# A change to a kernel

A Trainium2 kernel in Tile. Each change is traced through the code before it is run; then its result is given, and at the end why.

## The inputs

From the reference program:

~~~python
D_MODEL = 2048
BATCH = 1
SEQ = 256
DEPTH = 2
DEC_BATCH = 8
DEC_SEQ = 4
PAST_LEN = 2048
PAGE_SIZE = 128
N_META = 16
CONV_K = 4
CHUNK = 64
MIX_W = D_MODEL
GROUP_W = MIX_W // 4
N_HEADS_GRP = 4
HEAD_V = GROUP_W // N_HEADS_GRP
DN_DK = HEAD_V
GLA_DK = HEAD_V // 2
RET_DK = HEAD_V // 2
GLA_RANK = 16
GLA_TAU = 16
LRU_BLOCKS = N_HEADS_GRP
LRU_C = 8
ROPE_BASE = 10000.0
EPS = 1e-6
DN_QKV_W = 3 * N_HEADS_GRP * DN_DK
IN_SIZES = (DN_QKV_W, N_HEADS_GRP, N_HEADS_GRP, GROUP_W,
            N_HEADS_GRP * GLA_DK, N_HEADS_GRP * GLA_DK, GROUP_W, GLA_RANK,
            N_HEADS_GRP * RET_DK, N_HEADS_GRP * RET_DK, GROUP_W, MIX_W)
IN_W = sum(IN_SIZES)
kernel_name = 'hymba_delta_lru_gla_retention_step'
~~~

The reference program's inputs, by name, type and shape:

~~~text
x_prompt: float32 [1, 256, 2048]
x_sample: float32 [8, 4, 2048]
state_delta: float32 [2, 8, 4, 128, 128]
state_delta_conv: float32 [2, 8, 3, 1536]
state_lru: float32 [2, 8, 512]
state_lru_conv: float32 [2, 8, 3, 512]
state_gla: float32 [2, 8, 4, 64, 128]
state_ret: float32 [2, 8, 4, 64, 128]
meta_tokens: float32 [16, 2048]
norm_w: float32 [2, 2048]
w_in: float32 [2, 2048, 6168]
conv_a: float32 [2, 4, 1536]
a_log: float32 [2, 4]
dt_bias: float32 [2, 4]
norm_a: float32 [2, 128]
conv_b: float32 [2, 4, 512]
conv_b_bias: float32 [2, 512]
lru_wa: float32 [2, 4, 128, 128]
lru_ba: float32 [2, 512]
lru_wx: float32 [2, 4, 128, 128]
lru_bx: float32 [2, 512]
lru_lambda: float32 [2, 512]
gla_w2: float32 [2, 16, 256]
gla_b2: float32 [2, 256]
norm_c: float32 [2, 128]
w_out: float32 [2, 2048, 2048]
final_norm: float32 [2048]
~~~

## The kernel

This version passes the check below. Parts that the changes do not touch are left out, as marked.

~~~python
import math
from contextlib import ExitStack
import numpy as np
import concourse.bass as bass
import concourse.tile as tile
from concourse import mybir
from concourse._compat import with_exitstack
F32 = mybir.dt.float32
F32R = mybir.dt.float32r
U8 = mybir.dt.uint8
AF = mybir.ActivationFunctionType
ALU = mybir.AluOpType
PSUM = bass.MemoryType.PSUM
DRAM = bass.MemoryType.DRAM
L = 2
T = 304
TP = 272
KT = 16
NM = 16
NIN = 49
CH = [(0, 128), (128, 128), (256, 48)]
LEVELS = [64, 32, 16, 8, 4, 2, 1]
LN = {64: 256, 32: 256, 16: 256, 8: 272, 4: 272, 2: 304, 1: 304}
MLEV = [16, 8, 4, 2, 1]
def tile_order():
    o = [("small", 0)]
    def mat(m):
        for p in range(2):
            o.extend([(m + "q", p), (m + "k", p), (m + "v", 2 * p), (m + "v", 2 * p + 1)])
# ... lines 30 to 38 left out
KU = 4
HB = 4
RB = 4
NH = KT // KU
NW = 18
NN = 18
NS9 = 5
KEEP = 6
LATE = 19
RETIRE = 32
BACKLOG = 2
QUEUE = 2.5
MARGIN = 0.25
SLACK = 0.4
SLICED = ("levm", "cst", "par", "bufs", "cvo", "o", "xs")
BIG = ("xh", "xl", "xf")
FT = 4
SPARE = 6
GATES = [4, 5, 6, 7, 0, 1, 8, 9, 10, 11, 12, 13, 14, 15, 2, 3]
ORDER = tile_order()
def columns(kind, i):
    if kind == "conv":
        return (128 * i if i < 12 else 1544 + 128 * (i - 12)), 128
    base = {"gq": 2056, "gk": 2312, "gv": 2568, "rq": 3096, "rk": 3352, "rv": 3608, "gate": 4120}[kind]
    return base + 128 * i, 128
PC = {}
_n = 0
for _l in range(L):
    for _k, _w in (("nw", 16), ("cva", 48), ("cvb", 16), ("cbb", 4), ("lba", 4), ("lbx", 4), ("lam", 4),
                   ("na", 1), ("nc", 1), ("glb", 2), ("al", 1), ("dtb", 1)):
        PC[_k, _l] = _n
        _n += _w
PC["fn"] = _n
NPAR = _n + 16
CC = {}
# ... lines 74 to 78 left out
NCST = _n
def seq_of(c, j):
    if c < 2:
        return 0, j
    return (0, j) if j < 16 else (1 + (j - 16) // 4, (j - 16) % 4)
def slot(u, j):
    if j < 16:
        return 32 * (j // 4) + 16 * u + 8 + j % 4
    b, t = (j - 16) // 4, (j - 16) % 4
    return 32 * (b % 4) + 16 * u + 4 * (b // 4) + t
def constants():
    f = np.float32
    c = np.zeros((128, NCST), f)
    def put(name, a):
        c[:, CC[name]:CC[name] + a.shape[1]] = a
    put("id", np.eye(128, dtype=f))
    mask = np.full((128, T), -1e30, f)
    diag = np.zeros((128, T), f)
    lev = np.zeros((128, len(MLEV), T), f)
    lg = np.log(f(1.0) - f(2.0) ** (f(-5.0) - np.arange(4, dtype=f))).astype(f)
    D = np.zeros((128, 4, T), f)
    FS = np.zeros((128, 2, T), f)
    TS = np.zeros((128, 3, 4), f)
# ... lines 102 to 139 left out
        for dst, src, n in ((0, 0, 4), (32, 4, 4), (64, 8, 16)):
# ... lines 141 to 144 left out
    pos = np.concatenate([np.arange(TP), np.tile(2048 + np.arange(4), 8)]).astype(f)
# ... lines 146 to 149 left out
    ret = np.stack([np.concatenate([rot, FS[:, p], D[:, 2 * p], D[:, 2 * p + 1]], 1) for p in range(2)])
# ... lines 151 to 160 left out
class Clocks:
    def __init__(self):
        self.t = dict.fromkeys("PAVGSD", 0.0)
        self.wrote, self.read, self.slot = {}, {}, {}
        self.ready = 0.0
        self.last = ""
    @property
    def pe(self):
        return self.t["P"]
    def key(self, ap):
        n = ap.tensor.name
        n = self.slot.get(n, n)
        if n.split("_")[0] in BIG:
            return n, ap.offset % (KT * T) // T
        return (n, ap.offset) if n.split("_")[0] in SLICED else n
    def seen(self, table, k, kind="-"):
        end, by = table.get(k, (0.0, kind))
        return end if by == kind else end + 0.1
    def free(self, ap):
        k = self.key(ap)
        return max(self.seen(self.wrote, k), self.seen(self.read, k))
    def settled(self, ap):
        return self.seen(self.wrote, self.key(ap)) + SLACK <= self.pe
    def op(self, kind, cost, outs, ins):
# ... lines 185 to 204 left out
        self.ready = max(self.ready, end + MARGIN)
def size(ap):
    n = 1
    for s in ap.shape[1:]:
        n *= s
    return n
def price(kind, name, n, ap, cols):
    if kind == "P":
        rate = 0.0009 if name == "transpose" else 0.00167 if cols is None else 0.000425
# ... lines 214 to 227 left out
class Engine:
    def __init__(self, real, kind, clocks):
        self.real, self.kind, self.clocks = real, kind, clocks
    def __getattr__(self, name):
        f = getattr(self.real, name)
        def call(*a, **k):
            r = f(*a, **k)
            aps = [x for x in a if hasattr(x, "tensor")]
            out = k["out"] if "out" in k else aps.pop(0)
            ins = aps + [v for q, v in k.items() if q != "out" and hasattr(v, "tensor")]
            cols = None if self.kind == "P" else sum(size(x) == 1 for x in ins)
            if self.kind == "P" and ins[0].dtype == F32R:
                cols = 1
            self.clocks.op(self.kind, price(self.kind, name, size(out), out, cols), [out], ins)
            return r
        return call
class Threads:
    def __init__(self, clocks):
        self.live, self.clocks = [], clocks
    def add(self, g, first=False):
        t = [g, self.clocks.ready]
        self.live.insert(0, t) if first else self.live.append(t)
    def poll(self, slack=BACKLOG):
        c = self.clocks
        for t in list(self.live):
            if t[1] > c.pe or max(c.t["A"], c.t["V"]) > c.pe + slack or c.t["S"] > c.pe + QUEUE:
                continue
            c.ready = 0.0
            try:
                next(t[0])
                t[1] = c.ready
            except StopIteration:
                self.live.remove(t)
    def idle(self):
        self.clocks.t["P"] += 0.2
        self.poll()
@with_exitstack
def trunk(ctx: ExitStack, tc: tile.TileContext, I, O):
    nc = tc.nc
    clk = Clocks()
    pe, act, dve, pool, sp = (Engine(e, k, clk) for e, k in ((nc.tensor, "P"), (nc.scalar, "A"), (nc.vector, "V"),
                                                             (nc.gpsimd, "G"), (nc.sync, "S")))
    mul, add, sub = ALU.mult, ALU.add, ALU.subtract
    table = [None]
    SETS = {AF.Exp: ("natural_log_exp_and_others",), AF.Ln: ("natural_log_exp_and_others",),
            AF.Silu: ("silu_and_others",), AF.Sigmoid: ("sigmoid_and_others",),
            AF.Tanh: ("sigmoid_and_others", "silu_and_others")}
    def tables(func):
        want = SETS.get(func)
        if want and table[0] not in want:
            nc.scalar.preload_act_table_set(want[0])
            clk.t["A"] += 1.3
            table[0] = want[0]
    def activ(out, in_, func, **kw):
        tables(func)
        act.activation(out, in_, func, **kw)
    def fetch(out, in_):
        sp.dma_start(out=out, in_=in_)
    def store(out, in_):
        r = clk.ready
        sp.dma_start(out=out, in_=in_)
        clk.ready = r
    def settled(*bs):
        while not all(clk.settled(b) for b in bs):
            yield
    one = ctx.enter_context(tc.tile_pool(name="one", bufs=1))
    wp = ctx.enter_context(tc.tile_pool(name="wp", bufs=3))
    two = ctx.enter_context(tc.tile_pool(name="two", bufs=2))
    pm = ctx.enter_context(tc.tile_pool(name="pm", bufs=2, space=PSUM))
    pb = ctx.enter_context(tc.tile_pool(name="pb", bufs=3, space=PSUM))
    dr = ctx.enter_context(tc.tile_pool(name="dr", bufs=1, space=DRAM))
    ctx.enter_context(tc.manual_schedule())
    cst = one.tile([128, NCST], F32, name="cst")
    par = one.tile([128, NPAR], F32, name="par")
    levm = one.tile([128, len(MLEV), T], U8, name="levm")
    ones = one.tile([128, 128], F32, name="ones")
    eps = one.tile([128, 4], F32, name="eps")
    def C(name, a=0, n=1):
        return cst[:, CC[name] + a:CC[name] + a + n]
    def PA(name, l, a=0, n=1):
        k = PC[name, l] if (name, l) in PC else PC[name]
        return par[:, k + a:k + a + n]
    ident = C("id", 0, 128)
    xh = one.tile([128, KT, T], F32R, name="xh", tag="xh")
    xl = one.tile([128, KT, T], F32R, name="xl")
    rstd = one.tile([128, T], F32, name="rstd")
    ssq = one.tile([128, T], F32, name="ssq")
    bufs = one.tile([128, 16, 24], F32, name="bufs")
    cvo = one.tile([128, 16, 27], F32, name="cvo")
    lst = one.tile([128, L, 4, 8], F32, name="lst")
    lso = one.tile([128, 4, 9], F32, name="lso")
    w2 = one.tile([128, L, 256], F32, name="w2")
    col = one.tile([128, 4, 3, 4], F32, name="col")
    rowt = one.tile([128, T], F32, name="rowt")
    coef = one.tile([128, 1], F32, name="coef")
    nlam = one.tile([128, 8], F32, name="nlam")
    glP = [one.tile([128, T], F32, name=f"glP{p}") for p in range(2)]
    zpad = [one.tile([128, 384], F32, name=f"z{i}") for i in range(2)]
    lx = {k: one.tile([128, 384], F32, name=f"lx{k}") for k in "de"}
    ktb = one.tile([112, 128], F32, name="ktb")
    vtb = one.tile([112, 128], F32, name="vtb")
    els = one.tile([128, 12], F32, name="els")
    tsb = one.tile([128, 4], F32, name="tsb")
    o_dram = dr.tile([128, KT, T], F32, name="o_dram")
    xs_dram = dr.tile([128, KT, T], F32, name="xs_dram")
    scr_rows = [dr.tile([8, T], F32, name=f"rows{l}") for l in range(L)]
    def place(i, dtype):
        return one.tile([128, T], dtype, name=f"m{i}", tag=f"m{i}")
# ... lines 336 to 338 left out
    wides = [[0.0, one.tile([128, 384], F32, name=f"g{i}")] for i in range(NW)]
    narrows = [[0.0, one.tile([128, T], F32, name=f"n{i}")] for i in range(NN)]
    spare, lent = [], {}
    S9s = [[0.0, one.tile([128, 9, 128], F32, name=f"s9_{i}")] for i in range(NS9)]
    at = {"e": 0}
    def lend(old):
        spare.clear()
        lent.clear()
        for i in range(2 * KT):
            b = place(i, F32)
            lent[id(b)] = i // 2
            spare.append([max([clk.pe] + [clk.free(t) for t in old]), b])
    def ripe(q):
        return [x for x in q if x[0] <= clk.pe]
    def choose(wide):
        w = ripe(wides)
        if wide:
            return wides, w
        m = [x for x in ripe(spare) if lent[id(x[1])] >= at["e"] - RETIRE]
        n = ripe(narrows)
        if m and (at["e"] < LATE or not n):
            return spare, sorted(m, key=lambda x: -lent[id(x[1])])
        return (narrows, n) if n else (wides, w if len(w) > KEEP else [])
    def take(n=1, wide=False):
        r = []
        while len(r) < n:
            q, c = choose(wide)
            if c:
                q.remove(c[0])
                r.append(c[0][1])
            else:
                yield
        return r if n > 1 else r[0]
    def take_now(wide=False):
        for _ in range(600):
            q, c = choose(wide)
            if c:
                q.remove(c[0])
                return c[0][1]
            bg.idle()
        raise RuntimeError("no buffer")
    def give(*bs):
        for b in bs:
            q = spare if id(b) in lent else wides if b.shape[1] == 384 else narrows
            q.append([clk.free(b), b])
    def claim(kt):
        i = GATES.index(kt)
        bs = [x for x in ripe(spare) if lent[id(x[1])] == i]
        if len(bs) < 2:
            return False
        for x in bs:
            spare.remove(x)
        mh[kt], ml[kt] = place(2 * i, F32R), place(2 * i + 1, F32R)
        return True
    def take9():
        while not ripe(S9s):
            yield
        x = min(ripe(S9s), key=lambda x: x[0])
        S9s.remove(x)
        return x[1]
    def give9(*bs):
        S9s.extend([clk.free(b), b] for b in bs)
    turn = {}
    def spin(t, tag, n):
        turn[tag] = (turn.get(tag, -1) + 1) % n
        clk.slot[t.tensor.name] = f"{tag}{turn[tag]}"
        return t
    def pt(tag):
        return spin(pb.tile([128, 512], F32, tag=tag, name=tag), tag, 3)
    def pmain():
        return spin(pm.tile([128, 512], F32, tag="main", name="main"), "main", 2)
    units = []
    for l in range(L):
        for ph, n in (("in", NIN), ("out", KT)):
            units += [(l, ph, e, q) for e in range(n) for q in range(NH) if ph == "out" or e or q == 0]
    units[:FT * NH + 1] = [(0, "in", e, q) for q in range(NH) for e in range(1, FT + 1)] + units[:1]
    raws, his, los = {}, {}, {}
    def load(u):
        if u >= len(units):
            return
        l, ph, e, q = units[u]
        raws[u] = spin(wp.tile([128, KU, 128], F32, tag="raw", name="raw", bufs=RB), "raw", RB)
        if ph == "in" and e == 0:
            store(raws[u], I["w_small"][l])
        else:
            store(raws[u], (I["w_in"][l, e - 1] if ph == "in" else I["w_out"][l, e])[:, KU * q:KU * q + KU, :])
    def split(u):
        if u >= len(units):
            return
        r = raws.pop(u)
        if units[u][1] == "in" and units[u][2] == 0:
            his[u] = los[u] = r
            return
        his[u] = spin(wp.tile([128, KU, 128], F32R, tag="hi", name="hi", bufs=HB), "hi", HB)
        los[u] = spin(wp.tile([128, KU, 128], F32R, tag="lo", name="lo", bufs=HB), "lo", HB)
        activ(his[u], r, AF.Copy)
        dve.tensor_sub(los[u], r, his[u].bitcast(F32))
    bg = Threads(clk)
    got = {}
    def need(*keys):
        while not all(k in got and (not hasattr(got[k], "tensor") or clk.settled(got[k])) for k in keys):
            yield
    def x_piece(l, kt, x):
        x_split(l, kt, x)
        squares(kt, x)
    def x_split(l, kt, x):
        nw = PA("nw", l, kt)
        activ(xh[:, kt, :], x, AF.Copy, scale=nw)
        dve.scalar_tensor_tensor(xl[:, kt, :], x, nw, xh[:, kt, :].bitcast(F32), op0=mul, op1=sub)
    def squares(kt, x, sq=None, last=False):
        a = ssq[:, T - x.shape[-1]:]
        if kt == 0:
            activ(a, x, AF.Square)
        else:
            if sq is None:
                sq = spin(two.tile([128, T], F32, tag="sq", name="sq"), "sq", 2)
            sq = sq[:, T - x.shape[-1]:]
            activ(sq, x, AF.Square)
            if last:
                return sq
            pool.tensor_add(a, a, sq)
    def finish_rstd(c0=0, more=None):
        ps = pt("e")
        r = rstd[:, c0:]
        pe.matmul(ps[:, c0:T], ones, ssq[:, c0:], start=True, stop=more is None)
        if more is not None:
            pe.matmul(ps[:, c0:T], ones, more, start=False, stop=True)
        activ(r, ps[:, c0:T], AF.Ln, scale=1.0 / 2048, bias=eps[:, 0:1])
        activ(r, r, AF.Exp, scale=-0.5)
    def seqs(t):
        return t[:, 275:331].rearrange("p (b s) -> p b s", s=7)
    def fours(t):
        return t[:, TP:T].rearrange("p (b s) -> p b s", s=4)
    def evac_conv(l, i, ps):
        ct = spin(two.tile([128, 332], F32, tag="ct", name="ct", bufs=3), "ct", 3)
        out = take_now()
        sv = seqs(ct)
        pool.memset(ct[:, 0:3], 0.0)
        pool.tensor_copy(out=sv[:, :, 0:3], in_=bufs[:, i, :].rearrange("p (b s) -> p b s", s=3))
        dve.tensor_mul(ct[:, 3:275], ps[:, 0:TP], rstd[:, 0:TP])
        dve.tensor_mul(sv[:, :, 3:7], fours(ps), fours(rstd))
        pool.tensor_copy(out=cvo[:, i, 0:3], in_=ct[:, 272:275])
        pool.tensor_copy(out=cvo[:, i, 3:27].rearrange("p (b s) -> p b s", s=3), in_=sv[:, :, 4:7])
        bg.add(conv_taps(l, i, ct, out), first=True)
    def conv_taps(l, i, ct, out):
        yield
        sv = seqs(ct)
        acc = spin(two.tile([128, 332], F32, tag="acc", name="acc"), "acc", 2)
# ... lines 487 to 499 left out
    def evac_plain(key, ps, scale=None, c0=0):
        t = take_now(key[0] in ("gk", "rk"))
        if scale is None:
            dve.tensor_mul(t[:, c0:T], ps[:, c0:T], rstd[:, c0:])
        else:
            dve.scalar_tensor_tensor(t[:, :T], ps[:, :T], scale, rstd, op0=mul, op1=mul)
        got[key] = t
    def rows_thread(l):
# ... lines 508 to 516 left out
        R = slice(0, 64)
# ... lines 518 to 529 left out
        dve.tensor_scalar(a[R, :T], a[R, :T], coef[R, 0:1], None, op0=mul)
        dve.tensor_tensor_scan(rowt[0:4, :], C("rm", 0, T)[0:4], a[0:4, :T], 0.0, op0=mul, op1=add)
        yield
        v = fours(rowt[0:4])
        dve.tensor_sub(b[0:4, 0:32].rearrange("p (b s) -> p b s", s=4),
                       v[:, :, 3:4].to_broadcast([4, 8, 4]), v)
        activ(rowt[32:36, :], a[32:36, :T], AF.Copy)
        for c0, n in ((0, 128), (128, 128), (256, 16)):
            activ(rowt[64:68, c0:c0 + n], rowt[0:4, c0:c0 + n], AF.Identity, scale=-1.0,
                  bias=rowt[0:4, c0 + n - 1:c0 + n])
        yield
        activ(rowt[64:68, TP:T], b[0:4, 0:32], AF.Copy)
        yield
        store(scr_rows[l][0:4, :], rowt[0:4, :])
        store(scr_rows[l][4:8, :], rowt[32:36, :])
        yield
        ps = pt("e")
        for c, (c0, n) in enumerate(CH):
            pe.transpose(ps[:n, 128 * c:128 * c + 96], rowt[0:96, c0:c0 + n], ident[0:96, 0:96])
        for c, (c0, n) in enumerate(CH):
            q = lambda k: ps[:n, 128 * c + 32 * k:128 * c + 32 * k + 4]
# ... lines 551 to 577 left out
    def stash(l, kt, o):
        if at["e"] > RETIRE and len(ripe(narrows)) >= SPARE:
            got["o", l, kt] = o
        else:
            store(o_dram[:, kt, :], o[:, :T])
            give(o)
            got["o", l, kt] = None
    def spots(x, u, rows, src):
        x = x[rows].rearrange("p (j g w) -> p j g w", j=3, g=4)
        src = src[rows, 256:304].rearrange("p (j g t) -> p j g t", j=3, g=4)
        for j, c in ((0, 8), (1, 0), (2, 4)):
            pool.tensor_copy(out=x[:, j, :, 16 * u + c:16 * u + c + 4], in_=src[:, j])
    def reads(tag, x, S9):
        ps = pt(tag)
        for j in (1, 2, 0):
            for g in range(4):
                pe.matmul(ps[32 * g:32 * g + 32, 0:128], x[:, 128 * j + 32 * g:128 * j + 32 * g + 32],
                          S9[:, 4 * j - 3 + g if j else 0, :], start=j == 1, stop=j == 0)
        return ps[:, 0:128]
    def state_update(tag, lhsT, vm, S9):
        k = lhsT.shape[0]
        for p0, n in ((0, 4), (4, 4), (8, 1)):
            ps = pt(tag)
            pe.matmul(ps[:, :128 * n], lhsT, vm[:k, p0:p0 + n, :], start=True, stop=True)
            dve.tensor_add(S9[:, p0:p0 + n, :], S9[:, p0:p0 + n, :],
                           ps[:, :128 * n].rearrange("p (b v) -> p b v", v=128))
            yield
    def spread(vm, v, rows):
        pool.tensor_mul(vm[:rows], v[:rows, None, :].to_broadcast([rows, 9, 128]),
                        C("m9", 0, 9)[:rows, :, None].to_broadcast([rows, 9, 128]))
    def o_norm(tag, l, kt, ot, sq, wcol, scale, bias, lnscale):
        ps = pt(tag)
        pe.matmul(ps[:, :T], ones, sq[:, :T], start=True, stop=True)
        activ(sq[:, :T], ps[:, :T], AF.Ln, scale=scale, bias=bias)
        activ(sq[:, :T], sq[:, :T], AF.Exp, scale=-0.5, bias=lnscale)
        yield
        if wcol is None:
            dve.tensor_mul(ot[:, :T], ot[:, :T], sq[:, :T])
        else:
            dve.scalar_tensor_tensor(ot[:, :T], ot[:, :T], wcol, sq[:, :T], op0=mul, op1=mul)
        yield from settled(ot)
        stash(l, kt, ot)
    LNC = math.log(128.0 ** -0.5)
    def delta_thread(l, p, tag):
        hs = (2 * p, 2 * p + 1)
        yield from need(("rows", l))
        dk = dr.tile([2, 128, 320], F32, tag="dk", name="dk", bufs=4)
        dx = dr.tile([20, 1024], F32, tag="dx", name="dx", bufs=4)
        K, Q, V, KN, VB, KTL, Eb, AT, qe, egl = ({} for _ in range(10))
        yield from need(*[("conv", l, k + h) for h in hs for k in (0, 4, 8)])
        GB = yield from take(2)
        BB = yield from take(2, True)
        yield from settled(scr_rows[l])
        for h in range(2):
            fetch(GB[h][:, :T], scr_rows[l][hs[h]:hs[h] + 1, :].to_broadcast([128, T]))
            fetch(BB[h][:, :T], scr_rows[l][4 + hs[h]:5 + hs[h], :].to_broadcast([128, T]))
            for d, k in ((K, 4), (Q, 0), (V, 8)):
                d[h] = got.pop(("conv", l, k + hs[h]))
                activ(d[h][:, :T], d[h][:, :T], AF.Silu)
            yield
        KN = dict(enumerate((yield from take(2, True))))
# ... lines 639 to 646 left out
            activ(s[h][:, :T], s[h][:, :T], AF.Exp, scale=-0.5)
            pool.memset(KN[h][:, T:384], 0.0)
            yield
        for h in range(2):
            dve.tensor_mul(KN[h][:, :T], K[h][:, :T], s[h][:, :T])
            give(K[h], s[h])
            qe[h] = yield from take()
            activ(qe[h][:, :T], GB[h][:, :T], AF.Exp)
            activ(BB[h][:, :T], BB[h][:, :T], AF.Exp)
            pool.tensor_add(GB[h][:, :T], GB[h][:, :T], C("mask", 0, T))
            yield
        for h in range(2):
            for src, d, k in ((V, VB, 1), (KN, KTL, 3)):
                d[h] = yield from take(1, True)
                ps = pt(tag)
                for c, (c0, n) in enumerate(CH):
                    pe.transpose(ps[:n, 128 * c:128 * c + 128], src[h][:, c0:c0 + n], ident)
                for c, (c0, n) in enumerate(CH):
                    activ(d[h][:n, 128 * c:128 * c + 128], ps[:n, 128 * c:128 * c + 128], AF.Copy,
                          scale=col[:n, k, c, hs[h]:hs[h] + 1])
                if src is V:
                    give(V[h])
                yield
            egl[h] = one.tile([128, 11], F32, tag=f"egl{p}{h}", name="egl")
# ... lines 671 to 674 left out
            for c, (c0, n) in enumerate(CH):
                activ(e[:, c0:c0 + n], GB[h][:, c0:c0 + n], AF.Exp, bias=col[:, 0, c, hs[h]:hs[h] + 1])
            give(GB[h])
            yield
            pool.tensor_mul(BB[h][:, :T], BB[h][:, :T], e[:, :T])
            pool.memset(BB[h][:, T:320], 0.0)
            AT[h] = e
            yield
        BM = BB
        for h in range(2):
            ps1, ps2 = pt(tag), pt(tag)
            for c, (c0, n) in enumerate(CH):
                k = KN[h][:, 128 * c:128 * c + 128]
                pe.matmul(ps1[:, c0:c0 + n], k, KN[h][:, c0:c0 + n], start=True, stop=True)
                pe.matmul(ps2[:, c0:c0 + n], k, Q[h][:, c0:c0 + n], start=True, stop=True)
            dve.tensor_mul(BM[h][:, :T], ps1[:, :T], BM[h][:, :T])
            dve.tensor_mul(AT[h][:, :T], ps2[:, :T], AT[h][:, :T])
            activ(Q[h][:, :T], Q[h][:, :T], AF.Square)
            yield from settled(BM[h])
            store(dk[h], BM[h][:, :320])
        yield from settled(dk[0], dk[1])
        yield
        big = []
        for _ in range(3):
            big.append((yield from take9()))
        fl = [t.rearrange("p a b -> p (a b)") for t in big]
        bk = fl[0][0:80, :1024].rearrange("p (j i) -> p j i", i=32)
        xk = fl[1][0:80, :256].rearrange("p (m i) -> p m i", i=32)
        tk = fl[2][0:80, :256]
        for h in range(2):
            for c in range(3):
                na = 4 if c < 2 else 2
                src = dk[h]
                ap = bass.AP(tensor=src.tensor, offset=src.offset + 128 * c,
                             ap=[[32 * 320 + 32, na], [320, 32], [1, 32]])
                p0 = 10 * h + 4 * c
                sp.dma_start(out=bk[p0:p0 + na], in_=ap)
            clk.ready = 0.0
            yield
        sp.dma_start(out=fl[1][0:80, :256], in_=I["xid"])
        yield
        for r in range(1, 4):
            sp.dma_start(out=fl[0][20 * r:20 * r + 20, :1024], in_=fl[0][0:20, :1024])
        yield
        for j in range(31):
            n, m = 31 - j, j // 4 + 1
            tv = tk[:, :n * m].rearrange("p (m i) -> p m i", m=m)
            pool.tensor_mul(tv, bk[:, j:j + 1, j + 1:32].to_broadcast([80, m, n]),
                            xk[:, 0:m, j:j + 1].to_broadcast([80, m, n]))
            pool.tensor_sub(xk[:, 0:m, j + 1:32], xk[:, 0:m, j + 1:32], tv)
            if j % 3 == 2:
                yield
        yield from settled(fl[1])
        src = dx[0:20]
        for r in range(4):
            store(bass.AP(tensor=src.tensor, offset=src.offset + 32 * r, ap=[[1024, 20], [128, 8], [1, 32]]),
                  xk[20 * r:20 * r + 20])
        give9(*big)
        XB = yield from take(1, True)
        yield from settled(dx)
        xb = XB[:, :192].rearrange("p (h c i) -> p h c i", h=2, c=3)
        xt = XB[:, 192:384].rearrange("p (h c i) -> p h c i", h=2, c=3)
        pool.memset(XB[64:128, 0:192], 0.0)
        for h in range(2):
            src = dx[10 * h:10 * h + 10]
            sp.dma_start(out=xb[:, h, 0:2, :], in_=bass.AP(tensor=src.tensor, offset=src.offset,
                                                          ap=[[32, 128], [4096, 2], [1, 32]]))
            sp.dma_start(out=xb[0:64, h, 2, :], in_=bass.AP(tensor=src.tensor, offset=src.offset + 8192,
                                                            ap=[[32, 64], [1, 32]]))
        UF = dict(enumerate((yield from take(2, True))))
        MS = yield from take(1, True)
        X6 = yield from take()
        x6 = X6[:, :256].rearrange("p (h c i) -> p h c i", h=2, c=2)
        for h in range(2):
            pool.memset(UF[h], 0.0)
        pool.memset(X6[0:64, 0:256], 0.0)
        uf = {h: UF[h].rearrange("p (c i) -> p c i", c=3) for h in range(2)}
        yield
        dve.transpose(out=XB[:, 192:384], in_=XB[:, 0:192])
        for h in range(2):
            for a in range(4):
                nch = 3 if a < 2 else 2
                pool.tensor_copy(out=uf[h][32 * a:32 * a + 32, 0:nch, 32 * a:32 * a + 32],
                                 in_=xb[32 * a:32 * a + 32, h, 0:nch, :])
        yield
        activ(x6[0:32, :, :, 0:32], xt[0:32, :, 0:2, :], AF.Copy)
        activ(x6[32:64, :, :, 32:64], xt[32:64, :, 0:2, :], AF.Copy)
        bm = lambda h, a, b, c, n: BM[h][a:a + n, 128 * c + b:128 * c + b + n]
        ms = MS[:, :128].rearrange("p (h c i) -> p h c i", h=2, c=2)
        ms2 = MS[:, 128:384].rearrange("p (h c i) -> p h c i", h=2, c=2)
# ... lines 765 to 789 left out
        activ(ms2[64:128], va[64:128], AF.Copy)
        give(*BM)
        yield
        pa = pt(tag)
# ... lines 794 to 796 left out
        for h in range(2):
            activ(uf[h][0:64, 0:2, 64:128], va[0:64, h], AF.Copy, scale=-1.0)
        give(MS, XB, X6)
        VN, SS, S9 = {}, {}, {}
        for h in range(2):
            VN[h] = yield from take(1, True)
            SS[h] = yield from take()
            S9[h] = yield from take9()
            store(S9[h][:, 1:9, :], I["s_delta"][l, hs[h]])
        yield
        ch = lambda t, c, n=128: t[:n, 128 * c:128 * c + 128]
        ps = pt(tag)
# ... lines 809 to 838 left out
        LQ, SL = {}, {}
# ... lines 840 to 857 left out
        VM = {}
# ... lines 859 to 866 left out
        for h in range(2):
# ... lines 868 to 882 left out
            yield
            yield from o_norm(tag, l, hs[h], sel, lq, PA("na", l), 1e-6, eps[:, 1:2], eps[:, 2:3])
            give(lq)
        for h in range(2):
            yield from state_update(tag, ch(KTL[h], 2, 48), VM[h], S9[h])
            give(KTL[h])
            yield from settled(S9[h])
            store(O["p_delta"][l, hs[h]], S9[h][:, 0, :])
            store(O["s_delta"][l, hs[h]], S9[h][:, 1:9, :])
            give9(VM[h])
            give9(S9[h])
    def lru_thread(l, tag):
        yield from need(*[("conv", l, 12 + n) for n in range(4)])
        wb = yield from take9()
        wlru = wb.rearrange("p a b -> p (a b)")[:, :1024].rearrange("p (n t d) -> p n t d", n=4, t=2)
        fetch(wlru, I["w_lru"][l])
        x = [got.pop(("conv", l, 12 + n)) for n in range(4)]
        activ(nlam[:, 0:4], PA("lam", l, 0, 4), AF.Abs)
        activ(nlam[:, 0:4], nlam[:, 0:4], AF.Exp, scale=-1.0)
# ... lines 902 to 905 left out
        dve.tensor_scalar(nlam[:, 0:4], nlam[:, 0:4], 8.0, None, op0=mul)
        dve.tensor_scalar(nlam[:, 4:8], nlam[:, 0:4], -1.0, None, op0=mul)
        r, i, t = {}, {}, {}
        yield
        for n in range(4):
            r[n], i[n] = yield from take(2)
            ps1, ps2 = pt(tag), pt(tag)
            pe.matmul(ps1[:, :T], wlru[:, n, 0], x[n][:, :T], start=True, stop=True)
            pe.matmul(ps2[:, :T], wlru[:, n, 1], x[n][:, :T], start=True, stop=True)
            activ(r[n][:, :T], ps1[:, :T], AF.Sigmoid, bias=PA("lba", l, n))
            activ(i[n][:, :T], ps2[:, :T], AF.Sigmoid, bias=PA("lbx", l, n))
            if n:
                pool.tensor_mul(x[n - 1][:, :T], x[n - 1][:, :T], i[n - 1][:, :T])
            yield
        give9(wb)
        pool.tensor_mul(x[3][:, :T], x[3][:, :T], i[3][:, :T])
        yield
# ... lines 923 to 956 left out
        for n in range(4):
            pool.tensor_copy(out=lso[:, n, :], in_=t[n][:, 271:304:4])
            yield from settled(t[n])
            stash(l, 4 + n, t[n])
        yield
        store(O["lru"][l], lso)
    def pair_thread(l, p, m, tag):
        if m == "g":
            yield from need(("glP", l))
        yield from need((m + "q", l, p))
        if m == "r":
            tab = yield from take(2)
            tb = yield from take9()
            tq = tb.rearrange("p a b -> p (a b)")
            store(tq[:, :3 * T], I["ret"][p][:, :3 * T])
            for h in range(2):
                store(tab[h][:, :T], I["ret"][p][:, (3 + h) * T:(4 + h) * T])
            cos, sin, fs = (tq[:, k * T:k * T + T] for k in range(3))
        yield from need((m + "k", l, p))
        if m == "r":
            sw = yield from take(2)
            for t, s in zip((got["rq", l, p], got["rk", l, p]), sw):
                for b in range(0, 128, 32):
                    sp.dma_start(out=s[b:b + 32, :T], in_=t[b ^ 32:(b ^ 32) + 32, :T])
                clk.ready = 0.0
                yield
            yield from settled(*sw)
            yield
        yield from need((m + "v", l, 2 * p), (m + "v", l, 2 * p + 1))
        Q, K = got.pop((m + "q", l, p)), got.pop((m + "k", l, p))
        V = [got.pop((m + "v", l, 2 * p + h)) for h in range(2)]
        S9 = yield from take9()
        store(S9[:, 1:9, :], I["s_gla" if m == "g" else "s_ret"][l, p])
        qe = yield from take()
        kt = (yield from take()) if m == "g" else None
        AT = yield from take(2)
        VT = yield from take(2, True)
        if m == "g":
            P_ = glP[p]
            activ(qe[:, :T], P_, AF.Exp, scale=-1.0 / 16)
            dve.tensor_scalar(els[:, 0:2], P_[:, 127:256:128], -1.0 / 16, None, op0=mul)
            dve.tensor_scalar(els[:, 2:11], P_[:, 271:304:4], -1.0 / 16, None, op0=mul)
            dve.tensor_sub(fours(kt), fours(P_), fours(P_)[:, :, 3:4].to_broadcast([128, 8, 4]))
            pool.memset(K[:, T:384], 0.0)
            yield
# ... lines 1002 to 1036 left out
        else:
            D = yield from take()
            E = yield from take()
# ... lines 1040 to 1055 left out
            def gram(k):
                s = LEVELS[k]
                n = LN[s]
                Z = zpad[k % 2]
# ... lines 1060 to 1097 left out
        KTL = yield from take()
        ps, ps2 = pt(tag), pt(tag)
        src = kt if m == "g" else K
# ... lines 1101 to 1123 left out
        SS = yield from take()
# ... lines 1125 to 1165 left out
        give(sq, sel, SS, qe, *VT)
        yield from state_update(tag, ktb, vm, S9)
        nm = "gla" if m == "g" else "ret"
        yield from settled(S9)
        store(O["p_" + nm][l, p], S9[:, 0, :])
        store(O["s_" + nm][l, p], S9[:, 1:9, :])
        give9(vm)
        give9(S9)
    def skip(l):
        return NM if l == L - 1 else 0
    def gate_thread(l):
        c0 = skip(l)
        for k0 in range(0, KT, 2):
            ks = GATES[k0:k0 + 2]
            for kt in ks:
                while at["e"] < RETIRE or not claim(kt):
                    yield
            os_ = {}
            for kt in ks:
                yield from need(("o", l, kt))
                os_[kt] = got.pop(("o", l, kt))
                if os_[kt] is None:
                    os_[kt] = yield from take()
                    yield from settled(o_dram[:, kt, :])
                    fetch(os_[kt][:, :T], o_dram[:, kt, :])
            yield from need(*[("gate", l, kt) for kt in ks])
            gs = {kt: got.pop(("gate", l, kt)) for kt in ks}
            for kt in ks:
                activ(gs[kt][:, c0:T], gs[kt][:, c0:T], AF.Silu)
            yield
            for kt in ks:
                pool.tensor_mul(gs[kt][:, c0:T], gs[kt][:, c0:T], os_[kt][:, c0:T])
            yield
            for kt in ks:
                activ(mh[kt][:, c0:], gs[kt][:, c0:T], AF.Copy)
            yield
            for kt in ks:
                dve.tensor_sub(ml[kt][:, c0:], gs[kt][:, c0:T], mh[kt][:, c0:].bitcast(F32))
                give(gs[kt], os_[kt])
                got["m", l, kt] = 1
    def level_masks():
        yield from need(("conv", 0, 5))
        for k in range(len(MLEV)):
            b = yield from take()
            fetch(b[:, :T], I["lev"][:, k, :])
            yield
            pool.tensor_copy(out=levm[:, k, :], in_=b[:, :T])
            give(b)
            yield
    def mixers(l):
        if l:
            lend([*mh.values(), *ml.values()])
        def chain():
            yield from rows_thread(l)
            for m in "gr":
                for p in range(2):
                    yield from pair_thread(l, p, m, "e")
        def deltas():
            for p in range(2):
                yield from delta_thread(l, p, "d")
        bg.add(gate_thread(l))
        bg.add(deltas())
        bg.add(chain())
        bg.add(lru_thread(l, "e"))
    nc.scalar.preload_act_table_set("silu_and_others")
    table[0] = "silu_and_others"
    def load_x(k, n):
        for j in range(k, k + n):
            store(xin[j], I["x"][:, j, :])
    load_x(0, 1)
    store(par, I["par"])
    load(0)
    load_x(1, 1)
    load_x(2, 2)
    for u in range(1, RB):
        load(u)
    load_x(KU, KU)
    for t, v in ((ones, 1.0), (eps[:, 0:1], 1e-6), (eps[:, 1:2], 1e-12),
                 (eps[:, 2:3], LNC), (eps[:, 3:4], 1e-37), (rowt, 0.0), (col, 0.0),
                 (lx["d"], 0.0), (lx["e"], 0.0), (ktb, 0.0),
                 (vtb, 0.0), (zpad[0], 0.0), (zpad[1], 0.0)):
        pool.memset(t, v)
    for kt in range(KU):
        x_split(0, kt, xin[kt])
        if kt < HB - 1:
            split(kt)
            load(kt + RB)
    for kt in range(KU):
        squares(kt, xin[kt], sqs[kt % 6])
    def begin(u):
        kt = KU + u
        if kt < KT:
            x_split(0, kt, xin[kt])
        split(u + HB - 1)
        load(u + HB - 1 + RB)
        if kt < KT:
            squares(kt, xin[kt], sqs[kt % 6])
        if u % KU == 0 and u < 2 * KU:
            load_x(2 * KU + u, KU)
        if u == 5:
            store(cst, I["cst"])
            store(bufs, I["bufs"][0])
            store(lst, I["s_lru"])
            store(w2[64:80], I["w2"])
            store(tsb[64:112, :], I["cst"][0:48, CC["TS"] + 8:CC["TS"] + 12])
        if kt == KT:
            lend(xin + sqs)
            bg.add(level_masks())
    ys, xres, main, normed, xf = [], {}, {}, set(), None
    def evac_out(l, e, ps, xf):
        xb = xres.pop(e)
        xr = xb[:, skip(l):T]
        dve.tensor_add(xr, ps[:, skip(l):T], xr)
        if l == 0:
            store(xs_dram[:, e, :], xr)
            x_piece(1, e, xr)
            give(xb)
        else:
            ys.append(squares(e, xr, last=e == KT - 1))
            dve.tensor_scalar(xf[:, e, NM:], xr, PA("fn", 0, e), None, op0=mul)
            give(xb)
    for u, (l, ph, e, q) in enumerate(units):
        if u <= KT - KU:
            begin(u)
        else:
            split(u + HB - 1)
            load(u + HB - 1 + RB)
        if ph == "in" and q == 0:
            if u == 0 or units[u - 1][0] < l:
                mixers(l)
            at["e"] = e
        if ph == "out" and q == 0:
# ... lines 1298 to 1300 left out
            if e == 0 and l == L - 1:
                xf = one.tile([128, KT, T], F32, name="xf", tag="xh")
            if e == 0:
                while not all(("m", l, k) in got for k in range(KT)):
                    bg.idle()
            for k in ((0, 1) if e == 0 else (e + 1,)):
# ... lines 1307 to 1361 left out
OUTS = {"y": (128, KT, T - NM), "p_delta": (L, 4, 128, 128), "s_delta": (L, 4, 128, 8, 128),
        "cv": (L, 128, 16, 27), "lru": (L, 128, 4, 9), "p_gla": (L, 2, 128, 128), "s_gla": (L, 2, 128, 8, 128),
        "p_ret": (L, 2, 128, 128), "s_ret": (L, 2, 128, 8, 128)}
def pack(i):
# ... lines 1366 to 1384 left out
    p = np.zeros((128, NPAR), f)
    def put(name, l, a):
        k = PC[name, l] if (name, l) in PC else PC[name]
        p[:a.shape[0], k:k + a.shape[1]] = a
# ... lines 1389 to 1401 left out
    xid = np.zeros((4, 20, 8, 32), f)
# ... lines 1403 to 1417 left out
def unpack(r):
    y = r["y"].transpose(2, 1, 0).reshape(288, 2048)
    cv = r["cv"].reshape(L, 128, 16, 9, 3).transpose(0, 3, 4, 2, 1).reshape(L, 9, 3, 2048)
    lru = r["lru"].transpose(0, 3, 2, 1).reshape(L, 9, 512)
    mat = lambda a: a.reshape(L, 4, -1, 8, 128).transpose(0, 3, 1, 2, 4)
    pm = lambda a: a.reshape(L, 1, 4, -1, 128)
    out = (y[None, 0:256], y[256:].reshape(8, 4, 2048),
           pm(r["p_delta"]), cv[:, 0:1, :, :1536], lru[:, 0:1], cv[:, 0:1, :, 1536:], pm(r["p_gla"]), pm(r["p_ret"]),
           mat(r["s_delta"]), cv[:, 1:, :, :1536], lru[:, 1:], cv[:, 1:, :, 1536:], mat(r["s_gla"]), mat(r["s_ret"]))
    return tuple(np.ascontiguousarray(a) for a in out)
def kernel(**inputs):
# ... lines 1429 to 1433 left out
    I = {k: nc.dram_tensor(f"in_{k}_dram", v.shape, mybir.dt.from_np(v.dtype), kind="ExternalInput").ap()
         for k, v in packed.items()}
    O = {k: nc.dram_tensor(f"out_{k}_dram", s, F32, kind="ExternalOutput").ap() for k, s in OUTS.items()}
# ... lines 1437 to 1441 left out
~~~

## The check

Each version is built for the chip and then run in the instruction-level simulator with its race detector on. The run must end, and the outputs must be finite and agree with the reference within bounds. A version can fail by a data race, a semaphore race, a deadlock, NaN or inf, wrong values, a read of memory that it has not written, or a refusal by the build. The simulator fills memory that was never written with NaN and refuses most reads of bytes that still belong to an earlier tile. Tile gives a tile its slot at its first write; tiles of one tag take their slots in the order in which the code first writes them, while other ready work may be reordered; a deadlock over slots is found when the kernel is built. The race detector takes semaphore waits and drains, with what follows from them, as order. Queue order serves between TensorE's matmuls and transposes, except in the row-tile case below; on another engine it does not order a compute instruction's write after an earlier compute instruction's read, whatever the distance. It also counts as data races, when nothing orders them, two engines on one PSUM bank and 32-partition quadrant, reads included; two matmuls from different row tiles of one tiling mode into one bank and quadrant; and two Pool instructions in which different Q7 cores both read or both write the same 16 partitions, the cores being counted from each operand's start partition. A wait on an engine's compute instruction covers its earlier compute instructions. Most reads of SBUF or PSUM bytes last written under another tensor's name are refused, padding included.

## Change 1, to the kernel above

~~~diff
--- before.py
+++ after.py
@@ -46,9 +46,9 @@
 KEEP = 6
 LATE = 19
 RETIRE = 32
-BACKLOG = 2
-QUEUE = 2.5
-MARGIN = 0.25
+BACKLOG = 1.5
+QUEUE = 3.5
+MARGIN = 0.1
 SLACK = 0.4
 SLICED = ("levm", "cst", "par", "bufs", "cvo", "o", "xs")
 BIG = ("xh", "xl", "xf")
@@ -250,7 +250,7 @@
     def poll(self, slack=BACKLOG):
         c = self.clocks
         for t in list(self.live):
-            if t[1] > c.pe or max(c.t["A"], c.t["V"]) > c.pe + slack or c.t["S"] > c.pe + QUEUE:
+            if t[1] > c.pe or max(c.t["A"], c.t["V"]) > c.pe + slack:
                 continue
             c.ready = 0.0
             try:
@@ -281,12 +281,17 @@
     def activ(out, in_, func, **kw):
         tables(func)
         act.activation(out, in_, func, **kw)
-    def fetch(out, in_):
-        sp.dma_start(out=out, in_=in_)
     def store(out, in_):
         r = clk.ready
         sp.dma_start(out=out, in_=in_)
         clk.ready = r
+    def put(out, in_):
+        r = clk.ready
+        while clk.t["S"] > clk.pe + QUEUE:
+            clk.ready = 0.0
+            yield
+        clk.ready = max(clk.ready, r)
+        store(out, in_)
     def settled(*bs):
         while not all(clk.settled(b) for b in bs):
             yield
@@ -412,7 +417,7 @@
         for ph, n in (("in", NIN), ("out", KT)):
             units += [(l, ph, e, q) for e in range(n) for q in range(NH) if ph == "out" or e or q == 0]
     units[:FT * NH + 1] = [(0, "in", e, q) for q in range(NH) for e in range(1, FT + 1)] + units[:1]
-    raws, his, los = {}, {}, {}
+    raws, wholes, his, los = {}, {}, {}, {}
     def load(u):
         if u >= len(units):
             return
@@ -432,7 +437,10 @@
         his[u] = spin(wp.tile([128, KU, 128], F32R, tag="hi", name="hi", bufs=HB), "hi", HB)
         los[u] = spin(wp.tile([128, KU, 128], F32R, tag="lo", name="lo", bufs=HB), "lo", HB)
         activ(his[u], r, AF.Copy)
-        dve.tensor_sub(los[u], r, his[u].bitcast(F32))
+        wholes[u] = r
+    def low(u):
+        if u in wholes:
+            dve.tensor_sub(los[u], wholes.pop(u), his[u].bitcast(F32))
     bg = Threads(clk)
     got = {}
     def need(*keys):
@@ -540,8 +548,8 @@
         yield
         activ(rowt[64:68, TP:T], b[0:4, 0:32], AF.Copy)
         yield
-        store(scr_rows[l][0:4, :], rowt[0:4, :])
-        store(scr_rows[l][4:8, :], rowt[32:36, :])
+        yield from put(scr_rows[l][0:4, :], rowt[0:4, :])
+        yield from put(scr_rows[l][4:8, :], rowt[32:36, :])
         yield
         ps = pt("e")
         for c, (c0, n) in enumerate(CH):
@@ -579,7 +587,7 @@
         if at["e"] > RETIRE and len(ripe(narrows)) >= SPARE:
             got["o", l, kt] = o
         else:
-            store(o_dram[:, kt, :], o[:, :T])
+            yield from put(o_dram[:, kt, :], o[:, :T])
             give(o)
             got["o", l, kt] = None
     def spots(x, u, rows, src):
@@ -616,7 +624,7 @@
         else:
             dve.scalar_tensor_tensor(ot[:, :T], ot[:, :T], wcol, sq[:, :T], op0=mul, op1=mul)
         yield from settled(ot)
-        stash(l, kt, ot)
+        yield from stash(l, kt, ot)
     LNC = math.log(128.0 ** -0.5)
     def delta_thread(l, p, tag):
         hs = (2 * p, 2 * p + 1)
@@ -629,8 +637,8 @@
         BB = yield from take(2, True)
         yield from settled(scr_rows[l])
         for h in range(2):
-            fetch(GB[h][:, :T], scr_rows[l][hs[h]:hs[h] + 1, :].to_broadcast([128, T]))
-            fetch(BB[h][:, :T], scr_rows[l][4 + hs[h]:5 + hs[h], :].to_broadcast([128, T]))
+            yield from put(GB[h][:, :T], scr_rows[l][hs[h]:hs[h] + 1, :].to_broadcast([128, T]))
+            yield from put(BB[h][:, :T], scr_rows[l][4 + hs[h]:5 + hs[h], :].to_broadcast([128, T]))
             for d, k in ((K, 4), (Q, 0), (V, 8)):
                 d[h] = got.pop(("conv", l, k + hs[h]))
                 activ(d[h][:, :T], d[h][:, :T], AF.Silu)
@@ -647,6 +655,7 @@
             activ(s[h][:, :T], s[h][:, :T], AF.Exp, scale=-0.5)
             pool.memset(KN[h][:, T:384], 0.0)
             yield
+        yield from settled(*GB, *BB)
         for h in range(2):
             dve.tensor_mul(KN[h][:, :T], K[h][:, :T], s[h][:, :T])
             give(K[h], s[h])
@@ -691,7 +700,7 @@
             dve.tensor_mul(AT[h][:, :T], ps2[:, :T], AT[h][:, :T])
             activ(Q[h][:, :T], Q[h][:, :T], AF.Square)
             yield from settled(BM[h])
-            store(dk[h], BM[h][:, :320])
+            yield from put(dk[h], BM[h][:, :320])
         yield from settled(dk[0], dk[1])
         yield
         big = []
@@ -708,14 +717,12 @@
                 ap = bass.AP(tensor=src.tensor, offset=src.offset + 128 * c,
                              ap=[[32 * 320 + 32, na], [320, 32], [1, 32]])
                 p0 = 10 * h + 4 * c
-                sp.dma_start(out=bk[p0:p0 + na], in_=ap)
-            clk.ready = 0.0
-            yield
-        sp.dma_start(out=fl[1][0:80, :256], in_=I["xid"])
-        yield
+                yield from put(bk[p0:p0 + na], ap)
+        yield from put(fl[1][0:80, :256], I["xid"])
+        yield from settled(fl[0])
         for r in range(1, 4):
-            sp.dma_start(out=fl[0][20 * r:20 * r + 20, :1024], in_=fl[0][0:20, :1024])
-        yield
+            yield from put(fl[0][20 * r:20 * r + 20, :1024], fl[0][0:20, :1024])
+        yield from settled(*fl[:2])
         for j in range(31):
             n, m = 31 - j, j // 4 + 1
             tv = tk[:, :n * m].rearrange("p (m i) -> p m i", m=m)
@@ -727,20 +734,20 @@
         yield from settled(fl[1])
         src = dx[0:20]
         for r in range(4):
-            store(bass.AP(tensor=src.tensor, offset=src.offset + 32 * r, ap=[[1024, 20], [128, 8], [1, 32]]),
-                  xk[20 * r:20 * r + 20])
+            yield from put(bass.AP(tensor=src.tensor, offset=src.offset + 32 * r,
+                                   ap=[[1024, 20], [128, 8], [1, 32]]), xk[20 * r:20 * r + 20])
         give9(*big)
         XB = yield from take(1, True)
+        pool.memset(XB[64:128, 0:192], 0.0)
         yield from settled(dx)
         xb = XB[:, :192].rearrange("p (h c i) -> p h c i", h=2, c=3)
         xt = XB[:, 192:384].rearrange("p (h c i) -> p h c i", h=2, c=3)
-        pool.memset(XB[64:128, 0:192], 0.0)
         for h in range(2):
             src = dx[10 * h:10 * h + 10]
-            sp.dma_start(out=xb[:, h, 0:2, :], in_=bass.AP(tensor=src.tensor, offset=src.offset,
-                                                          ap=[[32, 128], [4096, 2], [1, 32]]))
-            sp.dma_start(out=xb[0:64, h, 2, :], in_=bass.AP(tensor=src.tensor, offset=src.offset + 8192,
-                                                            ap=[[32, 64], [1, 32]]))
+            yield from put(xb[:, h, 0:2, :], bass.AP(tensor=src.tensor, offset=src.offset,
+                                                     ap=[[32, 128], [4096, 2], [1, 32]]))
+            yield from put(xb[0:64, h, 2, :], bass.AP(tensor=src.tensor, offset=src.offset + 8192,
+                                                      ap=[[32, 64], [1, 32]]))
         UF = dict(enumerate((yield from take(2, True))))
         MS = yield from take(1, True)
         X6 = yield from take()
@@ -749,7 +756,7 @@
             pool.memset(UF[h], 0.0)
         pool.memset(X6[0:64, 0:256], 0.0)
         uf = {h: UF[h].rearrange("p (c i) -> p c i", c=3) for h in range(2)}
-        yield
+        yield from settled(XB)
         dve.transpose(out=XB[:, 192:384], in_=XB[:, 0:192])
         for h in range(2):
             for a in range(4):
@@ -802,7 +809,7 @@
             VN[h] = yield from take(1, True)
             SS[h] = yield from take()
             S9[h] = yield from take9()
-            store(S9[h][:, 1:9, :], I["s_delta"][l, hs[h]])
+            yield from put(S9[h][:, 1:9, :], I["s_delta"][l, hs[h]])
         yield
         ch = lambda t, c, n=128: t[:n, 128 * c:128 * c + 128]
         ps = pt(tag)
@@ -887,15 +894,15 @@
             yield from state_update(tag, ch(KTL[h], 2, 48), VM[h], S9[h])
             give(KTL[h])
             yield from settled(S9[h])
-            store(O["p_delta"][l, hs[h]], S9[h][:, 0, :])
-            store(O["s_delta"][l, hs[h]], S9[h][:, 1:9, :])
+            yield from put(O["p_delta"][l, hs[h]], S9[h][:, 0, :])
+            yield from put(O["s_delta"][l, hs[h]], S9[h][:, 1:9, :])
             give9(VM[h])
             give9(S9[h])
     def lru_thread(l, tag):
         yield from need(*[("conv", l, 12 + n) for n in range(4)])
         wb = yield from take9()
         wlru = wb.rearrange("p a b -> p (a b)")[:, :1024].rearrange("p (n t d) -> p n t d", n=4, t=2)
-        fetch(wlru, I["w_lru"][l])
+        yield from put(wlru, I["w_lru"][l])
         x = [got.pop(("conv", l, 12 + n)) for n in range(4)]
         activ(nlam[:, 0:4], PA("lam", l, 0, 4), AF.Abs)
         activ(nlam[:, 0:4], nlam[:, 0:4], AF.Exp, scale=-1.0)
@@ -906,7 +913,7 @@
         dve.tensor_scalar(nlam[:, 0:4], nlam[:, 0:4], 8.0, None, op0=mul)
         dve.tensor_scalar(nlam[:, 4:8], nlam[:, 0:4], -1.0, None, op0=mul)
         r, i, t = {}, {}, {}
-        yield
+        yield from settled(wb)
         for n in range(4):
             r[n], i[n] = yield from take(2)
             ps1, ps2 = pt(tag), pt(tag)
@@ -957,9 +964,9 @@
         for n in range(4):
             pool.tensor_copy(out=lso[:, n, :], in_=t[n][:, 271:304:4])
             yield from settled(t[n])
-            stash(l, 4 + n, t[n])
-        yield
-        store(O["lru"][l], lso)
+            yield from stash(l, 4 + n, t[n])
+        yield
+        yield from put(O["lru"][l], lso)
     def pair_thread(l, p, m, tag):
         if m == "g":
             yield from need(("glP", l))
@@ -968,25 +975,23 @@
             tab = yield from take(2)
             tb = yield from take9()
             tq = tb.rearrange("p a b -> p (a b)")
-            store(tq[:, :3 * T], I["ret"][p][:, :3 * T])
+            yield from put(tq[:, :3 * T], I["ret"][p][:, :3 * T])
             for h in range(2):
-                store(tab[h][:, :T], I["ret"][p][:, (3 + h) * T:(4 + h) * T])
+                yield from put(tab[h][:, :T], I["ret"][p][:, (3 + h) * T:(4 + h) * T])
             cos, sin, fs = (tq[:, k * T:k * T + T] for k in range(3))
         yield from need((m + "k", l, p))
         if m == "r":
             sw = yield from take(2)
             for t, s in zip((got["rq", l, p], got["rk", l, p]), sw):
                 for b in range(0, 128, 32):
-                    sp.dma_start(out=s[b:b + 32, :T], in_=t[b ^ 32:(b ^ 32) + 32, :T])
-                clk.ready = 0.0
-                yield
+                    yield from put(s[b:b + 32, :T], t[b ^ 32:(b ^ 32) + 32, :T])
             yield from settled(*sw)
             yield
         yield from need((m + "v", l, 2 * p), (m + "v", l, 2 * p + 1))
         Q, K = got.pop((m + "q", l, p)), got.pop((m + "k", l, p))
         V = [got.pop((m + "v", l, 2 * p + h)) for h in range(2)]
         S9 = yield from take9()
-        store(S9[:, 1:9, :], I["s_gla" if m == "g" else "s_ret"][l, p])
+        yield from put(S9[:, 1:9, :], I["s_gla" if m == "g" else "s_ret"][l, p])
         qe = yield from take()
         kt = (yield from take()) if m == "g" else None
         AT = yield from take(2)
@@ -1167,8 +1172,8 @@
         yield from state_update(tag, ktb, vm, S9)
         nm = "gla" if m == "g" else "ret"
         yield from settled(S9)
-        store(O["p_" + nm][l, p], S9[:, 0, :])
-        store(O["s_" + nm][l, p], S9[:, 1:9, :])
+        yield from put(O["p_" + nm][l, p], S9[:, 0, :])
+        yield from put(O["s_" + nm][l, p], S9[:, 1:9, :])
         give9(vm)
         give9(S9)
     def skip(l):
@@ -1187,12 +1192,12 @@
                 if os_[kt] is None:
                     os_[kt] = yield from take()
                     yield from settled(o_dram[:, kt, :])
-                    fetch(os_[kt][:, :T], o_dram[:, kt, :])
+                    yield from put(os_[kt][:, :T], o_dram[:, kt, :])
             yield from need(*[("gate", l, kt) for kt in ks])
             gs = {kt: got.pop(("gate", l, kt)) for kt in ks}
             for kt in ks:
                 activ(gs[kt][:, c0:T], gs[kt][:, c0:T], AF.Silu)
-            yield
+            yield from settled(*os_.values(), *gs.values())
             for kt in ks:
                 pool.tensor_mul(gs[kt][:, c0:T], gs[kt][:, c0:T], os_[kt][:, c0:T])
             yield
@@ -1207,8 +1212,8 @@
         yield from need(("conv", 0, 5))
         for k in range(len(MLEV)):
             b = yield from take()
-            fetch(b[:, :T], I["lev"][:, k, :])
-            yield
+            yield from put(b[:, :T], I["lev"][:, k, :])
+            yield from settled(b)
             pool.tensor_copy(out=levm[:, k, :], in_=b[:, :T])
             give(b)
             yield
@@ -1249,6 +1254,8 @@
         x_split(0, kt, xin[kt])
         if kt < HB - 1:
             split(kt)
+            if kt < HB - 2:
+                low(kt)
             load(kt + RB)
     for kt in range(KU):
         squares(kt, xin[kt], sqs[kt % 6])
@@ -1256,6 +1263,7 @@
         kt = KU + u
         if kt < KT:
             x_split(0, kt, xin[kt])
+        low(u + HB - 2)
         split(u + HB - 1)
         load(u + HB - 1 + RB)
         if kt < KT:
@@ -1288,6 +1296,7 @@
         if u <= KT - KU:
             begin(u)
         else:
+            low(u + HB - 2)
             split(u + HB - 1)
             load(u + HB - 1 + RB)
         if ph == "in" and q == 0:
~~~

### Trace

1. The diff, hunk by hunk.
- `BACKLOG`, `QUEUE`, `MARGIN`: pacing constants of the Python clock model.
- `poll`: loses the test on `c.t["S"]`.
- `fetch` is removed; generator `put` yields while the modelled SP queue is long, then calls `store`.
- `wholes`, `low`: the DVE subtraction that reads the `raw` tile (pool `wp`, `bufs=RB`=4) and writes `lo` leaves `split`.
- `rows_thread`, `stash`, `o_norm`: `store` becomes `put`, `stash` becomes a generator (`scr_rows`, `o_dram`).
- `delta_thread`: all DMAs go through `put`; `settled` is added on `GB`, `BB`, `fl`, `XB`; the memset of `XB[64:128, 0:192]` moves up.
- `lru_thread`, `pair_thread`, `gate_thread`, `level_masks`: the same replacement, with `settled` for some `yield`s.
- Prologue: `low(kt)` for `kt < HB - 2`.
- `begin` and the main loop: `low(u + HB - 2)` ahead of `split(u + HB - 1)`; `load(u + HB - 1 + RB)` is unchanged.

2. Is every `lo` written before its matmuls? The prologue calls `low(0)` and `low(1)`. Trip u calls `low(u + 2)`, so trip 0 covers unit 2 and trip 50 covers unit 52. There are 2·(1 + 48·4 + 16·4) = 514 units; unit 513 is split at trip 510 and finished at trip 511. The small unit never enters `wholes`, and `if u in wholes` skips it. Unit u is consumed at trip u, two trips after its `low`. The operands and engine are those of the old line, and every `lo` is covered.

3. Slots of `hi` and `lo` (4 each). `split(u + 3)` writes `hi` at trip u, reusing the slot of unit u−1, whose matmuls were written at trip u−1. `lo` of unit u+2 is first written at trip u, in unit order, while only u and u+1 are live. Pressure on these two tags does not rise.

4. Slots of `raw` (4).
- Prologue: loads 0 to 3 fill all four slots.
- kt=0: `split(0)`, `low(0)`, `load(4)`. Raw 0 has no reader left, so a slot is free. kt=1 is alike.
- kt=2: `split(2)`, no `low`, `load(6)`. Live are raws 2, 3, 4, 5. The earliest release is raw 2, after `low(2)`, which is written later, in `begin(0)`.
- Trip 0: `low(2)`, `split(3)`, `load(7)`. Live are 3, 4, 5, 6; raw 3 is read again by `low(3)` at trip 1.
- Trip 100: `load(107)` meets 103 to 106 live and needs `low(103)` of trip 101.
- Trip 506: `load(513)` needs `low(509)` of trip 507.

In the old code both reads of raw u+3 stood in `split`, before the load. Now every weight load asks for a fifth slot of four and waits on a DVE instruction written after it.

5. Can the load overwrite a raw that is still to be read? A tile gets its slot at its first write, and the slot is freed only after all accessors of the earlier tile, `low` among them. The load therefore waits; neither stale data nor a race follows from step 4.

6. Is a forward wait fatal in itself? In the passing code `his[u] = los[u] = r` keeps the small unit's raw (unit 16, for layer 0) live until trip 16, while `load(20)` is written at trip 13 with raws 16 to 19 live. So a load that waits on later-written work does build. That happens twice in the kernel, at unit 16 and at the start of layer 1, where the mixer threads have barely begun. It shows only that failure needs a real cycle.

7. The cycle. The Trainium skill, "PSUM — Partial Sum Buffer", states that the VectorE queue is strict FIFO. The Trainium skill, "DMA: Bandwidth & Descriptors", states that a DMA's semaphore wait happens on the issuing sequencer before dispatch. The kernel runs under `tc.manual_schedule()` and its `Clocks` keep one serial time per engine. With the written order kept on SP and DVE, the chain is:
- `load(u+7)` blocks SP until `low(u+3)`;
- a `put` written later in trip u stands behind it on SP;
- a DVE instruction of trip u that depends on that DMA stands ahead of `low(u+3)`.

These three wait on each other.

8. Does the prologue close the cycle? After `load(6)`, DVE runs `x_split` on `xin[3]` and `xin[4]`, both loaded before `load(4)`. At trip 0, `load_x(8, 4)` follows `load(7)`, but `xin[8]` is first read at trip 4, after `low(3)`. At trip 4, `load_x(12, 4)` is read from trip 8. The first trips stay open.

9. Do the threads close it? At `ph == "out"`, `e == 0`, `q == 0`, the loop `while not all(("m", l, k) in got ...): bg.idle()` runs after `load(u+7)` and before `low(u+3)`, for as long as the threads need. `take_now` idles in the same way inside evacuations. Printed chains that can fall inside such a stretch:
- `put(os_[kt][:, :T], o_dram[:, kt, :])`, then `pool.tensor_mul`, the `mh` copy and `dve.tensor_sub(ml[kt]...)`;
- `put(xb[...])`, `settled(XB)`, `dve.transpose(out=XB[:, 192:384], ...)`;
- `put(S9...)`, then `dve.tensor_add` in `state_update`.

`GATES` ends with 2 and 3, the heads of the second `delta_thread`, the longest chain. The guards `settled` and `ripe` compare modelled times only and know nothing of the blocked slot. The model also keys `low(u+3)` on the same `raw` slot name as `load(u+7)`, so it delays `low` until that load ends; this stalls the modelled clocks and lengthens trips. Roughly 500 trips carry the window. The polling points in lines 1307 to 1361, `price` and `tile_order` are left out, so the exact trip cannot be named.

10. Generators. Every printed call of `put` and `stash` carries `yield from`, so no DMA is silently dropped. Uses of `fetch` or `stash` in left-out lines cannot be seen, and nothing is assumed of them.

11. New yields and PSUM. In `rows_thread` both `put`s come before the `pt("e")` of the transposes. In `delta_thread`, `ps1` and `ps2` are consumed by the two `tensor_mul`s before `put(dk[h], ...)`. In `o_norm`, `ps` is read by the Ln before the first yield. No printed PSUM tile is held across a new yield.

12. The moved memset still precedes the DMAs into `xb`, and it covers `xb[64:128, h, 2, :]`, which no DMA writes, before `dve.transpose` reads columns 0:192. `give9(*big)`, `give(o)` and `give9(S9)` still follow their DMAs in the code, so Tile orders the next writer after those reads. No tile or pool size changes, so space is as before.

13. Weighing. Values, coverage, PSUM use and space hold. The certain finding is that each `load` now waits on a later-written `low`. It becomes a failure where a thread's DMA and a dependent DVE instruction share a trip, which the idle loops make likely. The version would pass if the builder moved other SP DMAs ahead of the blocked load, or if no such pair fell within one trip. The forecast is a deadlock over the `raw` slots, found when the kernel is built.

Verdict before the run: it deadlocks (chance of passing: 30 in 100).

### Result

The version deadlocked.

~~~text
DeadlockException: Deadlock detected!
Tile raw_5712 (needed by I-5713, InstDMACopy from kernel.py::234) is waiting for a slot of tag 'raw' (without tag= or offset=, a tile's tag is its name) of pool 'wp' (bufs=4); all of that tag's slots are held by raw_5516, raw_5570, raw_5626, raw_5652.
If the tiles on a line above must be live at the same time, raise bufs= for their tag or give some of them another tag.
  line 1446, in kernel: with tile.TileContext(nc) as tc:
~~~

## Trying a fix

Step 4 of the trace found this: tag 'raw' has bufs=4, and raw_5712 asks for a fifth slot while raw_5516, raw_5570, raw_5626 and raw_5652 hold all four. Each load must follow the `low` that frees its slot; loading one unit later needs no extra space.

~~~diff
--- before.py
+++ after.py
@@ -1257,5 +1257,5 @@
             if kt < HB - 2:
                 low(kt)
-            load(kt + RB)
+                load(kt + RB)
     for kt in range(KU):
         squares(kt, xin[kt], sqs[kt % 6])
@@ -1266,5 +1266,5 @@
         low(u + HB - 2)
         split(u + HB - 1)
-        load(u + HB - 1 + RB)
+        load(u + HB - 2 + RB)
         if kt < KT:
             squares(kt, xin[kt], sqs[kt % 6])
@@ -1299,5 +1299,5 @@
             low(u + HB - 2)
             split(u + HB - 1)
-            load(u + HB - 1 + RB)
+            load(u + HB - 2 + RB)
         if ph == "in" and q == 0:
             if u == 0 or units[u - 1][0] < l:
~~~

The prologue loads units 0 to 5, and trip u then loads unit u+6 after `low(u + 2)`, so ordinary loads find a slot whose readers are already written. Unit 513 is loaded at trip 507. The small unit still forces a forward wait. Space is unchanged. The remaining risk is a fault in the new `put` pacing or in left-out lines that this deadlock hid; a pass is likely. Chance of passing: 82 in 100.

The patched version passed the check.

The pass confirms the cause, though the patched version was not run on a chip. The patch cures the fault and gives up one trip of load-ahead. "Each load must follow the `low`" is too strong: `load(20)` to `load(22)`, at trips 14 to 16, still meet four live raws because the small unit's raw 16 is held, and the check passed. No hunk was tested alone.

## Why change 1 failed

The rule that decides the case comes from Tile's slot handling: when all slots of its tag are held, a tile waits at its first write until all accessors of one of the tiles that hold them are done. Before the change, `dve.tensor_sub(los[u], r, his[u].bitcast(F32))` stood in `split`, so the read that freed the slot was written ahead of the load, except around the small unit. The message does not name what holds `low` back.

On a chip. The build stops while the instructions are being ordered, so no program exists and nothing reaches a chip.

The trace in hindsight. Step 4 decided it, and its counts for trips 0, 100 and 506 hold. Its words "every weight load", and "each `load`" in step 13, overstate, since loads 0 to 5 find a free slot. In step 6 the forward wait at unit 16 is not one load: in the first kernel `load(20)` to `load(23)`, at trips 13 to 16, each meet four live raws.

The cycle of step 7 rested on a guess that `tc.manual_schedule()` keeps the written order on SP and DVE. Steps 8 and 9 rested partly on left-out lines: where `xin` is made, the polling points, the body of `Clocks.op`, `price` and `tile_order`. The result settles the doubt of step 13 that the builder might get round the blocked load.

It also agrees with steps 6 and 8: the waiting instruction is I-5713, so the early forward waits likely resolved. Which DMA and DVE instruction close the cycle is still not named; the chains of step 9 remain candidates. The pass of the patched version shows that the new `put` pacing and the lower `MARGIN` did not hide a second fault that the check sees.

To carry over. When a change delays the last reader of a tile in a rotating tag, recount the live tiles of that tag at each prefetch against `bufs`, and check that the reader which frees the slot is still written before the load that needs it. Where it is not, look for a cycle: the wait is fatal only if that reader in turn waits on something held behind the load.
